# A change to a kernel

A Trainium2 kernel in raw Bass. Each change is traced through the code before it is run; then its result is given, and at the end why.

## The inputs

From the reference program:

~~~python
D_MODEL = 1024
BATCH = 1
SEQ = 512
DEPTH = 1
HG_HEADS = 4
HG_KDIM = 128
HG_VDIM = 128
HG_WIDTH = HG_HEADS * HG_KDIM
HG_CHUNK = 64
ATT_GROUPS = ((128, 1), (512, 4), (2048, 16))
ATT_HEADS_PER_GROUP = 4
ATT_HEAD_DIM = 128
N_ATT_HEADS = ATT_HEADS_PER_GROUP * len(ATT_GROUPS)
ATT_QKV_WIDTH = N_ATT_HEADS * ATT_HEAD_DIM
ATT_WIDTH = ATT_HEADS_PER_GROUP * ATT_HEAD_DIM
ATT_BLOCK = 128
ALIBI_MAX = 8.0
COL_WIDTHS = (HG_WIDTH, HG_WIDTH, HG_HEADS * HG_VDIM, HG_HEADS * HG_VDIM,
              ATT_QKV_WIDTH, ATT_QKV_WIDTH, ATT_QKV_WIDTH, D_MODEL, D_MODEL)
IN_COLS = sum(COL_WIDTHS)
D_FF = 2816
CONV_W = 3
N_MOD = 6
EPS = 1e-6
kernel_name = "hybrid_hgrn2_dilated_attn_convffn_adaln"
_drawn_inputs = setup_inputs
def setup_inputs(seed: int = 0) -> dict:
    key = jax.random.key(seed)
    ks = jax.random.split(key, 18)
    nrm = jax.random.normal
    f32 = jnp.float32
    D = D_MODEL
    return {
        "x": nrm(ks[0], (BATCH, SEQ, D), f32),
        "c": nrm(ks[1], (BATCH, D), f32),
        "w_ada": nrm(ks[2], (DEPTH, D, N_MOD * D), f32) * (0.5 * D ** -0.5),
        "b_ada": nrm(ks[3], (DEPTH, N_MOD * D), f32) * 0.01,
        "g_norm_mix": 1.0 + 0.02 * nrm(ks[4], (DEPTH, D), f32),
        "w_in": nrm(ks[5], (DEPTH, D, IN_COLS), f32) * D ** -0.5,
        "lb_logits": 0.1 * nrm(ks[6], (DEPTH + 1, HG_WIDTH), f32),
        "g_hg_norm": 1.0 + 0.02 * nrm(ks[7], (DEPTH, HG_HEADS, HG_VDIM), f32),
        "w_branch_a": nrm(ks[8], (DEPTH, HG_HEADS * HG_VDIM, D), f32) * (HG_HEADS * HG_VDIM) ** -0.5,
        "w_branch_b": nrm(ks[9], (DEPTH, ATT_WIDTH, D), f32) * ATT_WIDTH ** -0.5,
        "w_out": nrm(ks[10], (DEPTH, D, D), f32) * D ** -0.5,
        "g_norm_ffn": 1.0 + 0.02 * nrm(ks[11], (DEPTH, D), f32),
        "w_up": nrm(ks[12], (DEPTH, D, 2 * D_FF), f32) * D ** -0.5,
        "conv_w": nrm(ks[13], (DEPTH, CONV_W, D_FF), f32) * CONV_W ** -0.5,
        "conv_b": 0.01 * nrm(ks[14], (DEPTH, D_FF), f32),
        "w_down": nrm(ks[15], (DEPTH, D_FF, D), f32) * D_FF ** -0.5,
        "g_final": 1.0 + 0.02 * nrm(ks[16], (D,), f32),
    }
def setup_inputs(seed=0):
    import zlib
    import numpy as np
    out = dict(_drawn_inputs(seed))
    spreads = {}
    factors = {'b_ada': 3.143,
     'g_norm_mix': 4.412,
     'lb_logits': 8.0,
     'g_hg_norm': 7.074,
     'g_norm_ffn': 13.767,
     'conv_b': 39.059,
     'g_final': 8.287}
    for name, (base, spread) in spreads.items():
        noise = np.random.default_rng([zlib.crc32(name.encode()), seed]).standard_normal(out[name].shape)
        drawn = base * np.exp(spread * noise) if base else spread * noise
        out[name] = __import__('jax').numpy.asarray(drawn.astype(out[name].dtype))
    for name, factor in factors.items():
        out[name] = (out[name] * factor).astype(out[name].dtype)
    return out
~~~

## The kernel

This version passes the check below. Parts that the changes do not touch are left out, as marked.

~~~python
from contextlib import ExitStack
import numpy as np
import concourse.bass as bass
from concourse import mybir
F32 = mybir.dt.float32
F32R = mybir.dt.float32r
I8 = mybir.dt.int8
ALU = mybir.AluOpType
ACT = mybir.ActivationFunctionType
AX_X = mybir.AxisListType.X
P = 128
D = 1024
S = 512
KT = D // P
TT = S // P
HEADS = 4
E_DIM = 128
CHUNK = 64
NCHUNK = S // CHUNK
HW = HEADS * 128
GROUPS = ((128, 1), (512, 4), (2048, 16))
NG = len(GROUPS)
ORDER = tuple(min(d, 4) for _, d in GROUPS)
D_FF = 2816
FT = D_FF // P
EPS = 1e-6
SCALE = float(E_DIM) ** -0.5
FAR = 1e36
KB = 1024
PAIRS = 2 * NG
U_HQ, U_HF, U_HI = 0, 2, 4
U_PAIR = 6
U_HG = U_PAIR + 3 * PAIRS
U_GA = U_HG + 2
U_GB = U_GA + 4
U_A = U_GB + 4
U_B = U_A + 2
U_OUT = U_B + 2
U_UP = U_OUT + 4
U_DOWN = U_UP + FT
N_UNITS = U_DOWN + FT // 2
C_HG, C_AQ = 3 * HW, 4 * HW
C_AK, C_AV = C_AQ + NG * HW, C_AQ + 2 * NG * HW
C_GATES = C_AQ + 3 * NG * HW
LEVELS = 6
SLOT_DIAG = 4
SLOT_LEVEL = 6
SLOT_KDT, SLOT_UPD, SLOT_O, SLOT_SS = 12, 13, 15, 16
SLOT_STAT = U_PAIR + 3 * PAIRS + 2
SLOT_BC = SLOT_STAT + 3
SLOT_ROW = U_A
MOD_FIRST = 8
MOD_KTS = 5
START = (("ada", 0), ("x", 0), ("ada", 4), ("xn", 0), ("unit", 0), ("ada", 1), ("h", 0), ("ada", 5), ("unit", 1),
         ("ada", 2), ("h", 1), ("ada", 6), ("ada", 3), ("h", 2), ("ada", 7), ("h", 3), ("unit", 2))
MOD_SLOT, MOD_TWICE = 17, (19, 20, 22, 23, 26)
MOD_UNITS = {}
for _u in range(MOD_SLOT, MOD_SLOT + 11):
    _n = MOD_FIRST + sum(len(v) for v in MOD_UNITS.values())
    MOD_UNITS[_u] = tuple(range(_n, _n + (2 if _u in MOD_TWICE else 1)))
START_ADA = [n for step, n in START if step == "ada"]
def pair(p):
    g = p // 2
    return g, 2 * (p % 2), ORDER[g]
def score_banks(p):
    return 2 if p // 2 == 0 else 1
def plan_banks():
    uses, table, turn = [0] * 8, {}, {"gemm": 0, "small": 0, "start": 0, "fourth": 0}
    def use(name, pool):
        banks = {"gemm": (0, 1, 2), "small": (3, 4, 5, 6, 7), "start": (3, 4, 5, 6), "fourth": (7,)}[pool]
        b = banks[turn[pool] % len(banks)]
        turn[pool] += 1
        table[name] = (b, uses[b])
        uses[b] += 1
    use("vec", "start")
    for k in range(2):
# ... lines 77 to 99 left out
def tiles_of(u):
    if U_HI <= u < U_PAIR or (U_PAIR <= u < U_HG and (u - U_PAIR) % 3 == 2) or U_A <= u < U_UP:
        return 4
    return 2
# ... lines 104 to 138 left out
BANKS = plan_banks()
BLOCKS0 = [(0, 0), (1, 0), (1, 1), (2, 1), (2, 2), (3, 2), (3, 3)]
BLOCKS1 = [(i, i) for i in range(TT)]
def blocks_of(p):
    return BLOCKS0 if p // 2 == 0 else BLOCKS1
def block_bank(p, n):
    if p // 2 == 0:
        return (0, n * P) if n < 3 else (1, (n - 3) * P)
    return 0, n * P
def layer_kernel(nc, x, c, w_ada, b_ada, g_norm_mix, w_in, lb_logits, g_hg_norm, w_branch_a, w_branch_b, w_out,
                 g_norm_ffn, w_up, conv_w, conv_b, w_down, g_final, out):
    with ExitStack() as ctx:
        BASE = 16512
        def at(name, kb, shape, dt=F32):
            return nc.alloc_sbuf_tensor_at(name, shape, dt, offset=BASE + int(kb * KB))
        raw = [at(f"w_raw{i}", 120 + 8 * i, [P, 2048]) for i in range(2)]
        whi = [at(f"w_hi{i}", 136 + 8 * i, [P, 2048], F32R) for i in range(2)]
        wlo = [at(f"w_lo{i}", 152 + 8 * i, [P, 2048], F32R) for i in range(2)]
        whi.append(at("w_hi_2", 64, [P, 2048], F32R))
        wlo.append(at("w_lo_2", 72, [P, 2048], F32R))
        h_hi = at("h_hi", 168, [P, KT, S], F32R)
        h_lo = at("h_lo", 184, [P, KT, S], F32R)
        x_in = at("x_in", 0, [P, TT, D])
        xn_in = at("xn_in", 16, [P, TT, D])
        ada = [at(f"ada{i}", 32 + 8 * i, [P, KT, 256]) for i in range(MOD_FIRST)]
        part = at("part", 96, [P, 4, 256])
        h_tmp = at("h_tmp", 100, [P, 4, S])
# ... lines 166 to 216 left out
        def small(name, cols, rows=P, dt=F32):
            nonlocal off
            t = at(name, off, [rows, cols], dt)
            off += -(-cols * 4 // 32) * 32 / KB
            return t
# ... lines 222 to 239 left out
        gp = small("gp", 16)
        ssq = small("ssq", 12)
        ssp = small("ssp", 16)
        rstd = small("rstd", 12)
        nmax = small("nmax", 48)
        ssum = small("ssum", 48)
        mx = small("mx", 8)
        eglast = small("eglast", 32)
        epsc = small("epsc", 1)
        mhalf = small("mhalf", 4)
        pick = small("pick", HEADS, HEADS, F32R)
        inv = at("inv", 62, [HEADS, S])
        assert BASE + off * KB <= nc.sbuf_usable_end, off
        B_ADA, G_MIX, G_FFN, G_HG, LB, C_ = 0, 48, 56, 64, 68, 76
        bank = [ctx.enter_context(nc.psum_tensor(f"bank{i}", [P, 512], F32)) for i in range(8)]
        def sem(name):
            return ctx.enter_context(nc.semaphore(name))
        full = [sem(f"bank_full{b}") for b in range(8)]
        free = [sem(f"bank_free{b}") for b in range(8)]
        raw_in = [sem(f"raw_in{i}") for i in range(2)]
        hi_done = sem("hi_done")
        lo_done = sem("lo_done")
        down_used = sem("down_used")
        x_in_s = [sem(f"x_landed{t}") for t in range(TT)]
        x_again = sem("x_again")
        vec_in = sem("vec_in")
        ada_in = [sem(f"ada_in{i}") for i in range(MOD_FIRST)]
        ada2_in = [sem(f"ada2_in{i}") for i in range(2)]
        part_done = sem("part_done")
        scaled_done = sem("scaled_done")
        rest_done = sem("rest_done")
        mod1_done = sem("mod1_done")
        part_chain = [sem("part_chain0"), sem("part_chain1")]
        gf_in = sem("gf_in")
        masks_done = sem("masks_done")
        consts = sem("consts")
        dchain = sem("dve_chain")
        glast_done = sem("glast_done")
        pchain = sem("pool_chain")
        csig_done, csilu_done, lbd_done = sem("csig_done"), sem("csilu_done"), sem("lbd_done")
        lb_done = sem("lb_done")
        sq_done = sem("sq_done")
        rstd_done = sem("rstd_done")
# ... lines 283 to 305 left out
        def claim(eng, name):
            b, n = BANKS[name]
            if n:
                eng.wait_ge(free[b], n)
            return bank[b]
        def filled(ins, name):
            ins.then_inc(full[BANKS[name][0]], 1)
        def ready(eng, name):
            b, n = BANKS[name]
            eng.wait_ge(full[b], n + 1)
            return bank[b]
        def release(ins, name):
            ins.then_inc(free[BANKS[name][0]], 1)
        def evacuated(eng, name):
            b, n = BANKS[name]
            eng.wait_ge(free[b], n + 1)
        def scaled_before(n):
            return START_ADA.index(n) * (KT - MOD_KTS)
        def h_part(which, k):
            return h_tmp[:, k % 4, :] if which == 0 else h_tmp2[k // 2 % 2][:, k % 2, :]
        def cols_of(w, c0):
            return w[0][:, bass.ds(c0, 256)].rearrange("(k p) c -> p k c", p=P)
        def unit_source(u):
            if u < U_PAIR:
                return cols_of(w_in, 256 * u)
            if u < U_HG:
                p, what = divmod(u - U_PAIR, 3)
                return cols_of(w_in, (C_AQ, C_AK, C_AV)[what] + 256 * p)
            if u < U_GA:
                return cols_of(w_in, C_HG + 256 * (u - U_HG))
            if u < U_A:
                return cols_of(w_in, C_GATES + 256 * (u - U_GA))
            if u < U_OUT:
                w, j = (w_branch_a, u - U_A) if u < U_B else (w_branch_b, u - U_B)
                return w[0][:, 512 * j:512 * j + 512].rearrange("(k p) c -> p k c", p=P)
            return cols_of(w_out, 256 * (u - U_OUT))
# ... lines 342 to 345 left out
        def _(sp):
            def rows(dst, r0, src, n):
                sp.dma_start(dst[r0:r0 + n, :], src).then_inc(vec_in, 16)
            rows(vec_rows, C_, c.rearrange("b (k p) -> (b k) p", p=P), 8)
            rows(vec_rows, B_ADA, b_ada.rearrange("l (k p) -> (l k) p", p=P), 48)
            rows(vec_rows, G_MIX, g_norm_mix.rearrange("l (k p) -> (l k) p", p=P), 8)
            rows(vec_rows, G_FFN, g_norm_ffn.rearrange("l (k p) -> (l k) p", p=P), 8)
            rows(vec_rows, G_HG, g_hg_norm.rearrange("l h p -> (l h) p"), 4)
            rows(vec_rows, LB, lb_logits.rearrange("l (k p) -> (l k) p", p=P), 8)
            rows(conv_rows, 0, conv_w.rearrange("l j (k p) -> (l j k) p", p=P), 66)
            rows(conv_rows, 66, conv_b.rearrange("l (k p) -> (l k) p", p=P), 22)
            def load_unit(u, src, slot):
                if not isinstance(u, int) or u >= 2:
                    sp.wait_ge(hi_done, u - 1)
                    sp.wait_ge(lo_done, u - 1)
                width = src.shape[2]
                sp.dma_start(raw[slot][:, :].rearrange("p (k c) -> p k c", c=width), src).then_inc(raw_in[slot], 16)
            for step, n in START:
                if step == "x":
                    for t in range(TT):
                        sp.dma_start(x_in[:, t, :], x_tok[:, t, :]).then_inc(x_in_s[t], 16)
                if step == "ada":
                    sp.dma_start(ada[n][:, :, :], cols_of(w_ada, 256 * n)).then_inc(ada_in[n], 16)
                if step == "unit":
                    load_unit(n, unit_source(n), n % 2)
            for u in range(U_UP):
                if u == U_B + 2:
                    ready(sp, ("g", U_B - 1, 3))
                    sp.wait_ge(yblo_done, HEADS)
                    sp.dma_start(x1[:, :, :], x_tok).then_inc(x_again, 16)
                    sp.dma_start(gf_row[:, :], g_final.rearrange("(a d) -> a d", a=1).broadcast_to([P, D])).then_inc(gf_in, 16)
                if u >= 3:
                    load_unit(u, unit_source(u), u % 2)
                if u == MOD_SLOT:
                    ready(sp, ("o", HEADS - 1))
                for n in MOD_UNITS.get(u, ()):
                    if n >= MOD_FIRST + 2:
                        sp.wait_ge(part_done, n - 1)
                    sp.dma_start(ada2[n % 2][:, :, :], cols_of(w_ada, 256 * n)).then_inc(ada2_in[n % 2], 16)
            with sp.Fori(0, FT // 2) as i:
                load_unit(2 * i + U_UP, cols_of(w_up, i * 256), 0)
                load_unit(2 * i + U_UP + 1, cols_of(w_up, i * 256 + D_FF), 1)
            def down_rows(i):
                return w_down[0][bass.ds(i * 256, 256), :].rearrange("(k p) c -> p k c", p=P)
            with sp.Fori(0, FT // 4) as i:
                load_unit(2 * i + U_DOWN, down_rows(2 * i), 0)
                load_unit(2 * i + U_DOWN + 1, down_rows(2 * i + 1), 1)
            load_unit(N_UNITS - 1, down_rows(FT // 2 - 1), 0)
            pieces = [(t, slice(0, D)) for t in range(TT - 1)] + [(TT - 1, slice(512 * i, 512 * i + 512)) for i in range(2)]
            for i, (t, cols) in enumerate(pieces):
                if t < TT - 2:
                    sp.wait_ge(y_done, t + 1)
                else:
                    sp.wait_ge(y_last[i - (TT - 2)], 1)
                sp.dma_start(out_tok[:, t, cols], x1[:, t, cols]).then_inc(out_done, 16)
            sp.wait_ge(out_done, 16 * (TT + 1))
        @block.gpsimd
        def _(pool):
            n_chain = [0]
            def link(ins):
                n_chain[0] += 1
                ins.then_inc(pchain, 1)
                pool.wait_ge(pchain, n_chain[0])
            def select(t, pattern, base, mult, op=ALU.is_ge, fill=0.0):
                link(pool.affine_select(out=t, in_=t, compare_op=op, fill=fill, base=base, pattern=pattern,
                                        channel_multiplier=mult))
# ... lines 412 to 416 left out
            def inverse_root(first, n):
                cols = slice(first, first + n)
                link(pool.tensor_scalar(rstd[:, cols], ssq[:, cols], 1.0 / D, EPS, ALU.mult, ALU.add))
                pool.tensor_tensor(rstd[:, cols], rstd[:, cols], mhalf[:, 0:n], ALU.pow).then_inc(rstd_done, 1)
            def build_distances():
                link(pool.memset(diag[:, :], 1.0))
                select(diag[:, :].rearrange("p (a t) -> p a t", a=4), [[0, 4], [1, P]], 0, -1, ALU.is_equal)
                for dist, n in ((dist0, 2), (dist1, 1)):
                    link(pool.iota(dist[:, :], [[-1, n * P]], base=(n - 1) * P, channel_multiplier=1,
                                   allow_small_or_imprecise_dtypes=True))
                    select(dist[:, :], [[-1, n * P]], (n - 1) * P, 1, fill=FAR)
                    if n == 2:
                        select(dist[:, :], [[1, n * P]], 0, -1, fill=FAR)
                pool.iota(dint[:, :], [[-1, P]], base=P, channel_multiplier=1).then_inc(consts, 1)
            def build_masks(levels):
                for j in levels:
                    half = 1 << j
                    nb = P // (2 * half)
                    m = masks[:, j, :].rearrange("p (rep blk tok) -> p rep blk tok", rep=4, blk=nb)
                    link(pool.memset(masks[:, j, :], 1.0))
                    select(m, [[0, 4], [-2 * half, nb], [0, half]], 0, 1)
                    pool.affine_select(out=m, in_=m, compare_op=ALU.is_ge, fill=0.0, base=half - 1,
                                       pattern=[[0, 4], [2 * half, nb], [0, half]],
                                       channel_multiplier=-1).then_inc(masks_done, 1)
            def low_h(which, k):
                pool.wait_ge(h_hi_done, which * KT + k + 1)
                pool.tensor_tensor(h_lo[:, k, :], h_part(which, k), h_hi[:, k, :].bitcast(F32),
                                   ALU.subtract).then_inc(h_lo_done[1], 1)
            def low_part(u, slot, parts=None):
                parts = slot if parts is None else parts
                pool.wait_ge(hi_done, u + 1)
                pool.tensor_tensor(wlo[parts][:, :], raw[slot][:, :], whi[parts][:, :].bitcast(F32),
                                   ALU.subtract).then_inc(lo_done, 1)
            for step, n in START:
                if step == "ada":
                    unit = ada[n]
                    for k in range(MOD_KTS + 1, KT):
                        pool.wait_ge(scaled_done, scaled_before(n) + k - MOD_KTS + 1)
                        ins = pool.tensor_tensor(unit[:, MOD_KTS, :], unit[:, MOD_KTS, :], unit[:, k, :], ALU.add)
                        if k < KT - 1:
                            link(ins)
                    ins.then_inc(rest_done, 1)
                if step == "x":
                    pool.wait_ge(sq_done, TT)
                    inverse_root(0, TT)
                if step == "unit" and n == 1:
                    pool.wait_ge(lo_done, 1)
                    low_part(1, 1)
                if step == "h":
                    low_h(0, 2 * n + 1)
            low_part(2, 0, parts=2)
            build_distances()
            for u in range(3, 6):
                low_part(u, u % 2)
                build_masks((2 * u - 6, 2 * u - 5))
            with pool.Fori(0, U_UP // 2 - 3) as i:
                low_part(2 * i + 6, 0)
                low_part(2 * i + 7, 1)
            low_part(U_UP, 0)
            pool.wait_ge(ssq_done, 1)
            inverse_root(TT, TT)
            for k in range(1, KT, 2):
                low_h(1, k)
            low_part(U_UP + 1, 1)
            with pool.Fori(0, (N_UNITS - U_UP) // 2 - 1) as i:
                low_part(2 * i + U_UP + 2, 0)
                low_part(2 * i + U_UP + 3, 1)
            low_part(N_UNITS - 1, 0)
            for t in range(TT):
                if t < TT - 2:
                    if t == 0:
                        pool.wait_ge(gf_in, 16)
                    pool.wait_ge(x2_done, 2 * t + 2)
                    pool.tensor_tensor(xg[:, t, :], x1[:, t, :], gf_row[:, :], ALU.mult).then_inc(xg_done, 1)
                pool.wait_ge(sq_done, TT + 2 * t + 2)
                col = 2 * TT + t
                link(pool.tensor_tensor(ssq[:, col:col + 1], ssp[:, 2 * t:2 * t + 1], ssp[:, 2 * t + 1:2 * t + 2], ALU.add))
                inverse_root(col, 1)
        @block.scalar
        def _(act):
            def high_part(slot, landed, parts=None):
                act.wait_ge(raw_in[slot], landed)
                parts = slot if parts is None else parts
                act.activation(whi[parts][:, :], raw[slot][:, :], ACT.Copy).then_inc(hi_done, 1)
            def unit_high(u):
                if u > U_DOWN + 1:
                    act.wait_ge(down_used, u - 1 - U_DOWN)
                elif u == 2:
                    act.wait_ge(part_done, 4)
                elif u > 2:
                    ready(act, ("g", u - 2, tiles_of(u - 2) - 1))
                high_part(u % 2, 16 * (u // 2 + 1), 2 if u == 2 else None)
            evacuated(act, "vec")
            act.activation(csig[:, :], vec[:, C_:C_ + 8], ACT.Sigmoid).then_inc(csig_done, 1)
            act.wait_ge(lbd_done, 1)
            act.activation(lb[:, :], lbd[:, :], ACT.Sigmoid).then_inc(lb_done, 1)
            def first_h(j):
                act.wait_ge(mod1_done, j + 1)
                for k in (2 * j, 2 * j + 1):
                    b = ready(act, ("xT", 0, k))
                    if k >= 4:
                        act.wait_ge(h_lo_done[k % 2], (k - 4) // 2 + 1)
                    release(act.activation(h_part(0, k), b[:, :], ACT.Identity, scale=a1[:, k:k + 1],
                                           bias=mod[:, k:k + 1]), ("xT", 0, k))
                for k in (2 * j, 2 * j + 1):
                    evacuated(act, ("xT", 0, k))
                    act.activation(h_hi[:, k, :], h_part(0, k), ACT.Copy).then_inc(h_hi_done, 1)
            act.wait_ge(consts, 1)
            act.activation(pick[:, :], ident[0:HEADS, 0:HEADS], ACT.Copy).then_inc(pick_done, 1)
            act.wait_ge(csilu_done, 1)
            for step, n in START:
                if step == "ada":
                    act.wait_ge(ada_in[n], 16)
                    for k in range(MOD_KTS, KT):
                        act.activation(ada[n][:, k, :], ada[n][:, k, :], ACT.Copy,
                                       scale=csilu[:, k:k + 1]).then_inc(scaled_done, 1)
                if step == "x":
                    for t in range(TT):
                        act.wait_ge(x_in_s[t], 16)
                        act.activation(squares[:, t, :], x_in[:, t, :], ACT.Square,
                                       accum_out=ssq[:, t:t + 1]).then_inc(sq_done, 1)
                if step == "xn":
                    act.wait_ge(rstd_done, 1)
                    for t in range(TT // 2):
                        act.activation(xn_in[:, t, :], x_in[:, t, :], ACT.Copy, scale=rstd[:, t:t + 1]).then_inc(xn_done[0], 1)
                if step == "unit":
                    unit_high(n)
                if step == "h":
                    first_h(n)
            def small_results(u):
                if u == SLOT_DIAG:
                    act.wait_ge(f_done, HEADS)
                    act.activation(hp[:, :, :], hp[:, :, :], ACT.Ln).then_inc(logf_done, 1)
                if SLOT_LEVEL <= u < SLOT_LEVEL + LEVELS:
                    level_exp(u - SLOT_LEVEL)
                if u == SLOT_KDT:
                    act.wait_ge(p_done, LEVELS)
                    act.activation(dec[:, :, :], hp[:, :, :], ACT.Exp).then_inc(eg_done, 1)
                    g_last = hp[:, :, :].rearrange("p h (c t) -> p (h c) t", t=CHUNK)[:, :, CHUNK - 1]
                    act.activation(eglast[:, :], g_last, ACT.Exp).then_inc(glast_done, 1)
                    act.wait_ge(kdif_done, 1)
                    act.activation(dec[:, :, :], dec[:, :, :], ACT.Exp).then_inc(ke_done, 1)
                if u == SLOT_KDT + 1:
                    b = ready(act, ("kdT", TT - 1))
                    release(act.activation(kd[:, TT - 1, :], b[:, :], ACT.Copy), ("kdT", TT - 1))
                if u == SLOT_O + 1:
                    for h in range(HEADS):
                        b = ready(act, ("o", h))
                        release(act.activation(o_sb[:, h, :], b[:, :], ACT.Copy), ("o", h))
                if u == SLOT_SS + 1:
                    for h in range(HEADS):
# ... lines 568 to 590 left out
                if SLOT_BC < u <= SLOT_BC + HEADS:
                    h = u - SLOT_BC - 1
                    act.wait_ge(ybfull_done, h + 1)
                    act.activation(yb_hi[:, h, :], og[:, 0, h, :], ACT.Copy).then_inc(ybhi_done, 1)
                if u in (SLOT_ROW + 1, SLOT_ROW + 2):
                    w = u - SLOT_ROW - 1
                    if w == 1:
                        act.wait_ge(yblo_done, HEADS)
                    for i in range(2):
                        b = ready(act, ("row", w, i))
                        row = (g1_row, g2_row)[w]
                        release(act.activation(row[:, 512 * i:512 * i + 512], b[:, :], ACT.Copy), ("row", w, i))
            def level_exp(j):
                half = 1 << j
                pv = hp[:, :, :].rearrange("p h (blk pos tok) -> p (h blk) pos tok", pos=2, tok=half)
                dv = dec[:, :, :].rearrange("p h (blk pos tok) -> p (h blk) pos tok", pos=2, tok=half)
                act.wait_ge(d1_done, j + 1)
                act.activation(dv[:, :, 1, :], pv[:, :, 1, :], ACT.Exp)
                act.activation(dv[:, :, 0, :], dv[:, :, 0, :], ACT.Exp).then_inc(e_done, 1)
            def softmax_exp(p):
                g, h0, _ = pair(p)
                for hh in range(2):
                    act.wait_ge(nmax_done, 2 * p + hh + 1)
                    at_ = 0
                    for q in range(TT):
                        n = sum(b[0] == q for b in blocks_of(p)) * P
                        col = (g * TT + q) * HEADS + h0 + hh
                        ins = act.activation(prob[:, hh, at_:at_ + n], prob[:, hh, at_:at_ + n], ACT.Exp, scale=SCALE,
                                             bias=nmax[:, col:col + 1], accum_out=ssum[:, col:col + 1])
                        at_ += n
                    ins.then_inc(prob_done, 1)
            def copy_probT(p, hh):
                for j in range(score_banks(p)):
                    b = ready(act, ("T", p, hh, j))
                    n = sum(block_bank(p, i)[0] == j for i in range(len(blocks_of(p)))) * P
                    release(act.activation(probT[:, hh, 3 * P * j:3 * P * j + n], b[:, 0:n], ACT.Copy), ("T", p, hh, j))
            def scatter_o(p, hh):
                g, h0, d = pair(p)
                b = ready(act, ("O", p, hh))
                release(act.activation(og[:, g, h0 + hh, :].rearrange("p (l res) -> p res l", res=d),
                                    b[:, :].rearrange("p (res l) -> p res l", res=d), ACT.Copy), ("O", p, hh))
            def gather_row(dst, name, g):
                d = ORDER[g]
                b = ready(act, (name, g))
                release(act.activation(dst[:, g, :].rearrange("p (l res) -> p res l", res=d),
                                    b[0:HEADS, :].rearrange("p (res l) -> p res l", res=d), ACT.Copy), (name, g))
            def evacuate(u):
                if u < U_HI:
# ... lines 639 to 658 left out
                elif U_HG <= u < U_GA:
# ... lines 660 to 665 left out
                    for t in range(2):
                        h = 2 * (u - U_HG) + t
                        act.wait_ge(yfull_done, h + 1)
                        act.activation(ya_hi[:, h, :], yh[:, h, :], ACT.Copy).then_inc(yahi_done, 1)
                elif U_GA <= u < U_A:
                    dst, u0 = (sga, U_GA) if u < U_GB else (sgb, U_GB)
# ... lines 672 to 676 left out
                elif U_B <= u < U_OUT:
                    if u == U_B:
                        act.wait_ge(yblo_done, HEADS)
                    for t in range(4):
                        f = 4 * (u - U_B) + t
                        act.wait_ge(mfull_done, f + 1)
                        act.activation(m_hi[:, f, :], sgb[:, f, :], ACT.Copy).then_inc(mhi_done, 1)
                elif u >= U_OUT:
                    v = u - U_OUT
# ... lines 686 to 700 left out
            for k in range(KT):
                evacuated(act, ("xT", 1, k))
                act.activation(h_hi[:, k, :], h_part(1, k), ACT.Copy).then_inc(h_hi_done, 1)
            high_part(1, 8 * (U_UP + 2))
            CW = convc[:, :]
            with act.Fori(0, FT // 2) as i:
# ... lines 707 to 715 left out
                for t in range(2):
                    act.wait_ge(free[2 + t], BANKS[f"val{t}"][1] + 1 + i)
                    act.activation(act_hi[:, bass.ds(2 * i + t, 1), :].rearrange("p a s -> p (a s)"), gelu[:, t, :],
                                   ACT.Copy).then_inc(ahi_done, 1)
                high_part(1, 8 * (U_UP + 4) + 16 * i)
            for u in range(U_DOWN + 2, N_UNITS):
                unit_high(u)
            def scaled_out(t, cols, landed):
                act.wait_ge(rstd_done, 3 + t)
                act.activation(x1[:, t, cols], xg[:, t, cols], ACT.Copy,
                               scale=rstd[:, 2 * TT + t:2 * TT + t + 1]).then_inc(landed, 1)
            for t in range(TT):
                for half in range(2):
# ... lines 729 to 739 left out
        def _(pe):
            def mm(o, lhsT, rhs, start=True, stop=True, **kw):
                return pe.matmul(o, lhsT, rhs, start=start, stop=stop, **kw)
            def transpose(o, i):
                return pe.transpose(o, i, ident[0:i.shape[0], 0:i.shape[0]])
# ... lines 745 to 749 left out
            def modulation(b, col, n, sums):
                pe.wait_ge(part_done, n + 1)
                for t in range(2):
                    ins = mm(b[:, col + t:col + t + 1], sums[:, t * P:(t + 1) * P], ones[:, 0:1])
                return ins
            def transposed_h(which, k):
# ... lines 756 to 766 left out
                filled(ins, ("xT", which, k))
            def unit_parts(u, slot, width):
                pe.wait_ge(lo_done, u + 1)
                return [w[slot][:, :].rearrange("p (k c) -> p k c", c=width) for w in (whi, wlo)]
            def three_passes(o, lhs, rhs, k, last_k, start=None, skip=False):
                for i, (a, bb) in enumerate(((0, 0), (0, 1), (1, 0))):
                    ins = mm(o, lhs[a], rhs[bb], start=(k == 0 and i == 0) if start is None else start and i == 0,
                             stop=k == last_k and i == 2, skip_group_check=skip)
                return ins
            def feature_tile(o, parts, c0, acts, kts=KT):
                for k in range(kts):
                    ins = three_passes(o, [w[:, k, c0:c0 + P] for w in parts], [a[:, k, :] for a in acts], k, kts - 1)
                return ins
            def token_tile(o, parts, acts, tokens, kts=range(KT)):
                for k in kts:
                    if acts[0] is m_hi:
                        pe.wait_ge(mlo_done, k + 1)
                    ins = three_passes(o, [tokens(a[:, k, :]) for a in acts], [w[:, k, :] for w in parts], k, KT - 1)
                return ins
            def plain_tokens(t):
                return lambda a: a[:, t * P:(t + 1) * P]
            def dilated_tokens(t, d):
                if d == 1:
                    return plain_tokens(t)
                return lambda a: a.rearrange("p (l res) -> p res l", res=d)[:, t, :]
# ... lines 792 to 831 left out
            def small(u):
# ... lines 833 to 842 left out
                if SLOT_LEVEL <= u < SLOT_LEVEL + LEVELS:
# ... lines 844 to 846 left out
                    for h in range(HEADS):
                        b = claim(pe, ("lev", j, h))
                        for t in range(TT):
                            tok = slice(t * P, (t + 1) * P)
                            ins = mm(b[:, tok], z[:, h, tok], z[:, h, tok])
                        filled(ins, ("lev", j, h))
# ... lines 853 to 859 left out
                if u in (SLOT_UPD, SLOT_UPD + 1):
                    for c in (range(4) if u == SLOT_UPD else range(4, NCHUNK - 1)):
                        t, rows = c // 2, slice(64 * (c % 2), 64 * (c % 2) + 64)
                        evacuated(pe, ("kdT", t))
                        b = claim(pe, ("upd", c))
# ... lines 865 to 867 left out
                if u == SLOT_O:
# ... lines 869 to 873 left out
                    for h in range(HEADS):
                        b = claim(pe, ("o", h))
                        for t in range(TT):
                            tok = slice(t * P, (t + 1) * P)
                            mm(b[:, tok], hv[:, t, h * P:(h + 1) * P], scT[:, h, tok], start=t == 0, stop=False,
                               skip_group_check=True)
                        for c in range(1, NCHUNK):
                            st = st_a[:, c - 1, :] if c < 5 else st_b[:, c - 5, :]
                            tok = slice(c // 2 * P, c // 2 * P + P)
                            ins = mm(b[:, tok], st[:, h * P:(h + 1) * P], (zz[0], q_odd)[c % 2][:, h, tok], start=False,
                                     stop=c == NCHUNK - 1, skip_group_check=True)
# ... lines 885 to 932 left out
                    pe.wait_ge(pick_done, 1)
                    for g in range(NG):
                        b = claim(pe, ("bc", h, g))
                        rows = pick[:, h:h + 1].broadcast_to([HEADS, P])
                        mm(b[:, :], rows, wg_hi[:, g, :], stop=False)
                        filled(mm(b[:, :], rows, wg_lo[:, g, :], start=False), ("bc", h, g))
                if u in (SLOT_ROW, SLOT_ROW + 1):
                    w = u - SLOT_ROW
                    pe.wait_ge(gp_done, 1)
                    for i in range(2):
                        b = claim(pe, ("row", w, i))
                        for k in range(4):
                            n = 8 * w + 4 * i + k
                            ins = transpose(b[:, k * P:(k + 1) * P], gp[:, n:n + 1].broadcast_to([P, P]))
                        filled(ins, ("row", w, i))
                if u in MOD_UNITS:
                    b = claim(pe, ("mod2", u))
                    for i, n in enumerate(MOD_UNITS[u]):
                        ins = modulation(b, 2 * i, n, part2[n % 4])
                    filled(ins, ("mod2", u))
            def growing_products(j, u):
                parts = unit_parts(u, u, 256)
                for t in range(2):
                    b = claim(pe, ("g", u, t)) if j == 0 else bank[BANKS["g", u, t][0]]
                    for k in (2 * j, 2 * j + 1):
                        if t == 0:
                            pe.wait_ge(h_lo_done[k % 2], k // 2 + 1)
                        ins = three_passes(b[:, :], [w[:, k, t * P:(t + 1) * P] for w in parts],
                                           [a[:, k, :] for a in (h_hi, h_lo)], k, KT - 1, skip=True)
                    if j == KT // 2 - 1:
                        filled(ins, ("g", u, t))
            for k in range(2):
                transposed_h(0, k)
            for j in range(KT // 2):
                b = claim(pe, ("mod1", j))
                for i in range(2):
                    n = 2 * j + i
                    ins = modulation(b, 2 * i, n, part[:, n % 4, :])
                filled(ins, ("mod1", j))
                if j:
                    growing_products(j - 1, 0)
                    growing_products(j - 1, 1)
                if j < KT // 2 - 1:
# ... lines 976 to 985 left out
            with pe.Fori(0, FT // 2) as i:
                for half, name in enumerate(("gate", "val")):
                    parts = unit_parts(2 * i + U_UP + half, half, 256)
                    two = [BANKS[f"{name}{t}"] for t in range(2)]
                    if name == "gate":
                        for bk, n in two:
                            pe.wait_ge(free[bk], i + n)
                        for k in range(KT):
                            pe.wait_ge(h_lo_done[k % 2], KT // 2 + k // 2 + 1)
                            for t, (bk, _) in enumerate(two):
                                ins = three_passes(bank[bk][:, :], [a[:, k, t * P:(t + 1) * P] for a in parts],
                                                   [a[:, k, :] for a in (h_hi, h_lo)], k, KT - 1, skip=True)
                                if k == KT - 1:
                                    ins.then_inc(full[bk], 1)
                        continue
                    for t, (bk, n) in enumerate(two):
                        pe.wait_ge(free[bk], i + n)
                        feature_tile(bank[bk][:, :], parts, t * P, (h_hi, h_lo)).then_inc(full[bk], 1)
            for i in range(FT // 2):
                u = U_DOWN + i
                parts = unit_parts(u, u % 2, 1024)
                pe.wait_ge(alo_done, 2 * i + 2)
                for t in range(TT):
                    tok = slice(t * P, (t + 1) * P)
                    for half in range(2):
                        if i == 0:
                            claim(pe, ("y", t, half))
                        for kk in range(2):
                            k = 2 * i + kk
                            ins = three_passes(bank[2 * t + half][:, :], [a[:, k, tok] for a in (act_hi, act_lo)],
                                               [w[:, kk, half * 512:half * 512 + 512] for w in parts], k, FT - 1)
                        if i == FT // 2 - 1:
                            filled(ins, ("y", t, half))
# ... lines 1019 to 1021 left out
        def _(dve):
            n_chain = [0]
            def link(ins):
                n_chain[0] += 1
                ins.then_inc(dchain, 1)
                dve.wait_ge(dchain, n_chain[0])
# ... lines 1028 to 1030 left out
            release(dve.tensor_copy(convc[:, :], b[:, 84:172]), "vec")
            tt(lbd[:, :], vec[:, LB:LB + 4], vec[:, LB + 4:LB + 8], ALU.subtract).then_inc(lbd_done, 1)
            dve.wait_ge(csig_done, 1)
            tt(csilu[:, :], csig[:, :], vec[:, C_:C_ + 8], ALU.mult).then_inc(csilu_done, 1)
            dve.wait_ge(lb_done, 1)
            link(ts(oml[:, :], lb[:, :], -1.0, 1.0, ALU.mult, ALU.add))
            n_part = [0, 0]
            def partial_sums(unit, sums, kts=KT, rest=0):
                dve.wait_ge(csilu_done, 1)
                for k in range(kts):
                    dst = sums if k % 2 == 0 else unit[:, 1, :]
                    sc = csilu[:, k:k + 1]
                    if k >= 2:
                        dve.wait_ge(part_chain[k % 2], n_part[k % 2])
                        ins = stt(dst, unit[:, k, :], sc, dst, ALU.mult, ALU.add)
                    else:
                        ins = ts(dst, unit[:, k, :], sc, None, ALU.mult)
                    ins.then_inc(part_chain[k % 2], 1)
                    n_part[k % 2] += 1
                for i in range(2):
                    dve.wait_ge(part_chain[i], n_part[i])
                ins = tt(sums, sums, unit[:, 1, :], ALU.add)
                if rest:
                    link(ins)
                    dve.wait_ge(rest_done, rest)
                    ins = tt(sums, sums, unit[:, kts, :], ALU.add)
                ins.then_inc(part_done, 1)
            def low_h(which, k):
                dve.wait_ge(h_hi_done, which * KT + k + 1)
                tt(h_lo[:, k, :], h_part(which, k), h_hi[:, k, :].bitcast(F32), ALU.subtract).then_inc(h_lo_done[0], 1)
            for j in range(KT // 2):
                for i in range(2):
                    n = j + i * KT // 2
                    dve.wait_ge(ada_in[n], 16)
                    if j >= 2:
                        ready(dve, ("mod1", j - 2))
                    partial_sums(ada[n], part[:, (2 * j + i) % 4, :], MOD_KTS, START_ADA.index(n) + 1)
                    if i == 0 and j:
                        low_h(0, 2 * j - 2)
                    elif i == 0:
                        dve.wait_ge(rstd_done, 1)
                        for t in range(TT // 2, TT):
                            dve.wait_ge(x_in_s[t], 16)
                            ts(xn_in[:, t, :], x_in[:, t, :], rstd[:, t:t + 1], None, ALU.mult).then_inc(xn_done[1], 1)
                b = ready(dve, ("mod1", j))
                cols, scales = slice(2 * j, 2 * j + 2), slice(KT + 2 * j, KT + 2 * j + 2)
                tt(mod[:, cols], b[:, 0:2], vec[:, B_ADA + 2 * j:B_ADA + 2 * j + 2], ALU.add)
                release(tt(mod[:, scales], b[:, 2:4], vec[:, B_ADA + KT + 2 * j:B_ADA + KT + 2 * j + 2], ALU.add), ("mod1", j))
                evacuated(dve, ("mod1", j))
                stt(a1[:, cols], mod[:, scales], 1.0, vec[:, G_MIX + 2 * j:G_MIX + 2 * j + 2], ALU.add,
                    ALU.mult).then_inc(mod1_done, 1)
                if j == 0:
                    dve.wait_ge(hi_done, 1)
                    tt(wlo[0][:, :], raw[0][:, :], whi[0][:, :].bitcast(F32), ALU.subtract).then_inc(lo_done, 1)
            low_h(0, KT - 2)
            def make_h():
                for k in range(KT):
                    b = ready(dve, ("xT", 1, k))
                    if k >= 5 and k % 2:
                        dve.wait_ge(h_lo_done[1], KT // 2 + (k - 4) // 2 + 1)
                    release(ts(h_part(1, k), b[:, :], a2[:, k:k + 1], mod[:, 24 + k:25 + k], ALU.mult, ALU.add),
                            ("xT", 1, k))
                    if k % 2:
                        low_h(1, k - 1)
            def small_results(u):
                if u == SLOT_DIAG:
                    dve.wait_ge(consts, 2)
                    link(ts(dint[:, :], dint[:, :], 3, None, ALU.bitwise_and))
                    link(ts(dist2[:, :], dint[:, :], FAR, None, ALU.mult))
                    tt(dist2[:, :], dist2[:, :], dist1[:, :], ALU.add)
                if u == 0:
                    dve.memset(scT[:, :, :], 0.0)
                if u - 1 in MOD_UNITS:
                    units = MOD_UNITS[u - 1]
                    b = ready(dve, ("mod2", u - 1))
                    cols = slice(2 * units[0], 2 * units[-1] + 2)
                    release(tt(mod[:, cols], b[:, 0:2 * len(units)], vec[:, cols], ALU.add), ("mod2", u - 1))
                if u == max(MOD_UNITS) + 1:
# ... lines 1109 to 1121 left out
                if u == SLOT_KDT:
# ... lines 1123 to 1125 left out
                    dc = dec[:, :, :].rearrange("p h (c t) -> p (h c) t", t=CHUNK)
                    tt(dc, pc[:, :, CHUNK - 1:CHUNK].broadcast_to([P, HEADS * NCHUNK, CHUNK]), pc, ALU.subtract).then_inc(kdif_done, 1)
                    dve.wait_ge(ke_done, 1)
                    tt(zz[1][:, :, :], hk[:, :, :], dec[:, :, :], ALU.mult).then_inc(kdec_done, 1)
# ... lines 1130 to 1168 left out
            def level_scores(j):
                half = 1 << j
                m = masks[:, j, :].rearrange("p (blk tok) -> p blk tok", tok=half)
                dve.wait_ge(masks_done, j + 1)
                for h in range(HEADS):
                    b = ready(dve, ("lev", j, h))
                    second = [a.rearrange("p (blk pos tok) -> p blk pos tok", pos=2, tok=half)[:, :, 1, :]
                              for a in (scT[:, h, :], b[:, :])]
                    release(dve.copy_predicated(second[0], m, second[1]), ("lev", j, h))
            def level_factors(j):
# ... lines 1179 to 1185 left out
                total = v["p"][:, :, 0, half - 1:half].broadcast_to([P, HEADS * S // (2 * half), half])
                tt(v["d"][:, :, 0, :], total, v["p"][:, :, 0, :], ALU.subtract).then_inc(d1_done, 1)
                dve.wait_ge(e_done, j + 1)
                tt(v["z"][:, :, 1, :], v["q"][:, :, 1, :], v["d"][:, :, 1, :], ALU.mult)
# ... lines 1190 to 1239 left out
            def group_weights():
# ... lines 1241 to 1257 left out
                link(dve.tensor_copy(wg_hi[:, :, :], m_row[:, :, :]))
                tt(wg_lo[:, :, :], m_row[:, :, :], wg_hi[:, :, :].bitcast(F32), ALU.subtract).then_inc(crow_done, 1)
            def merge_groups(h):
                for g in range(NG):
                    b = ready(dve, ("bc", h, g))
                    release(tt(og[:, g, h, :], og[:, g, h, :], b[:, :], ALU.mult), ("bc", h, g))
                for g in range(NG):
                    evacuated(dve, ("bc", h, g))
                link(tt(og[:, 0, h, :], og[:, 0, h, :], og[:, 1, h, :], ALU.add))
                tt(og[:, 0, h, :], og[:, 0, h, :], og[:, 2, h, :], ALU.add).then_inc(ybfull_done, 1)
                dve.wait_ge(ybhi_done, h + 1)
                tt(yb_lo[:, h, :], og[:, 0, h, :], yb_hi[:, h, :].bitcast(F32), ALU.subtract).then_inc(yblo_done, 1)
            def evacuate(u):
                if u < U_HF:
# ... lines 1272 to 1301 left out
                elif u < U_GA:
# ... lines 1303 to 1309 left out
                    for t in range(2):
                        h = 2 * (u - U_HG) + t
                        dve.wait_ge(yahi_done, h + 1)
                        tt(ya_lo[:, h, :], yh[:, h, :], ya_hi[:, h, :].bitcast(F32), ALU.subtract).then_inc(yalo_done, 1)
                elif U_A <= u < U_B:
                    for t in range(4):
# ... lines 1316 to 1322 left out
                elif U_B <= u < U_OUT:
                    for t in range(4):
# ... lines 1325 to 1329 left out
                        dve.wait_ge(mhi_done, f + 1)
                        tt(m_lo[:, f, :], sgb[:, f, :], m_hi[:, f, :].bitcast(F32), ALU.subtract).then_inc(mlo_done, 1)
                elif u >= U_OUT:
                    if u == U_OUT:
# ... lines 1334 to 1366 left out
            CW = convc[:, :]
            with dve.Fori(0, FT // 2) as i:
# ... lines 1369 to 1382 left out
                for t in range(2):
                    dve.wait_ge(ahi_done, 2 * i + t + 1)
                    hi = act_hi[:, bass.ds(2 * i + t, 1), :].rearrange("p a s -> p (a s)")
                    lo = act_lo[:, bass.ds(2 * i + t, 1), :].rearrange("p a s -> p (a s)")
                    tt(lo, gelu[:, t, :], hi.bitcast(F32), ALU.subtract).then_inc(alo_done, 1)
            dve.wait_ge(gf_in, 16)
            for i in range(2):
# ... lines 1390 to 1402 left out
_INS = ["x", "c", "w_ada", "b_ada", "g_norm_mix", "w_in", "lb_logits", "g_hg_norm", "w_branch_a", "w_branch_b",
        "w_out", "g_norm_ffn", "w_up", "conv_w", "conv_b", "w_down", "g_final"]
_OUT = ((1, 512, 1024), "float32")
def kernel(**inputs):
# ... lines 1407 to 1410 left out
    for name in _INS:
        a = np.ascontiguousarray(inputs[name])
        arrays[f"in_{name}_dram"] = a
        args.append(nc.dram_tensor(f"in_{name}_dram", a.shape, mybir.dt.from_np(a.dtype), kind="ExternalInput").ap())
    shape, dtype = _OUT
    args.append(nc.dram_tensor("out_dram", shape, mybir.dt.from_np(np.dtype(dtype)), kind="ExternalOutput").ap())
# ... lines 1417 to 1420 left out
~~~

## The check

Each version is built for the chip and then run in the instruction-level simulator with its race detector on. The run must end, and the outputs must be finite and agree with the reference within bounds. A version can fail by a data race, a semaphore race, a deadlock, NaN or inf, wrong values, a read of memory that it has not written, or a refusal by the build. The simulator fills memory that was never written with NaN and refuses most reads of bytes that still belong to an earlier tile. The race detector takes semaphore waits and drains, with what follows from them, as order. Queue order serves between TensorE's matmuls and transposes, except in the row-tile case below; on another engine it does not order a compute instruction's write after an earlier compute instruction's read, whatever the distance. It also counts as data races, when nothing orders them, two engines on one PSUM bank and 32-partition quadrant, reads included; two matmuls from different row tiles of one tiling mode into one bank and quadrant; and two Pool instructions in which different Q7 cores both read or both write the same 16 partitions, the cores being counted from each operand's start partition. A wait on an engine's compute instruction covers its earlier compute instructions. Most reads of SBUF or PSUM bytes last written under another tensor's name are refused, padding included.

## Change 1, to the kernel above

~~~diff
--- before.py
+++ after.py
@@ -51,8 +51,8 @@
 SLOT_ROW = U_A
 MOD_FIRST = 8
 MOD_KTS = 5
-START = (("ada", 0), ("x", 0), ("ada", 4), ("xn", 0), ("unit", 0), ("ada", 1), ("h", 0), ("ada", 5), ("unit", 1),
-         ("ada", 2), ("h", 1), ("ada", 6), ("ada", 3), ("h", 2), ("ada", 7), ("h", 3), ("unit", 2))
+START = (("ada", 0), ("x", 0), ("xn", 0), ("ada", 4), ("share", 0), ("ada", 1), ("h", 0), ("ada", 5), ("share", 1),
+         ("ada", 2), ("h", 1), ("ada", 6), ("share", 2), ("ada", 3), ("h", 2), ("ada", 7), ("share", 3), ("h", 3), ("unit", 2))
 MOD_SLOT, MOD_TWICE = 17, (19, 20, 22, 23, 26)
 MOD_UNITS = {}
 for _u in range(MOD_SLOT, MOD_SLOT + 11):
@@ -258,6 +258,8 @@
         free = [sem(f"bank_free{b}") for b in range(8)]
         raw_in = [sem(f"raw_in{i}") for i in range(2)]
         hi_done = sem("hi_done")
+        share_in = [sem(f"share_in{j}") for j in range(KT // 2)]
+        hi_share, lo_share = sem("hi_share"), sem("lo_share")
         lo_done = sem("lo_done")
         down_used = sem("down_used")
         x_in_s = [sem(f"x_landed{t}") for t in range(TT)]
@@ -366,6 +368,10 @@
                         sp.dma_start(x_in[:, t, :], x_tok[:, t, :]).then_inc(x_in_s[t], 16)
                 if step == "ada":
                     sp.dma_start(ada[n][:, :, :], cols_of(w_ada, 256 * n)).then_inc(ada_in[n], 16)
+                if step == "share":
+                    for u in range(2):
+                        sp.dma_start(raw[u][:, 512 * n:512 * n + 512].rearrange("p (k c) -> p k c", c=256),
+                                     unit_source(u)[:, 2 * n:2 * n + 2, :]).then_inc(share_in[n], 16)
                 if step == "unit":
                     load_unit(n, unit_source(n), n % 2)
             for u in range(U_UP):
@@ -459,9 +465,15 @@
                 if step == "x":
                     pool.wait_ge(sq_done, TT)
                     inverse_root(0, TT)
-                if step == "unit" and n == 1:
-                    pool.wait_ge(lo_done, 1)
-                    low_part(1, 1)
+                if step == "share":
+                    for u in range(2):
+                        cols = slice(512 * n, 512 * n + 512)
+                        if n < KT // 2 - 1:
+                            pool.wait_ge(hi_share, 2 * n + u + 1)
+                        else:
+                            pool.wait_ge(hi_done, u + 1)
+                        pool.tensor_tensor(wlo[u][:, cols], raw[u][:, cols], whi[u][:, cols].bitcast(F32),
+                                           ALU.subtract).then_inc(lo_share if n < KT // 2 - 1 else lo_done, 1)
                 if step == "h":
                     low_h(0, 2 * n + 1)
             low_part(2, 0, parts=2)
@@ -495,7 +507,7 @@
         @block.scalar
         def _(act):
             def high_part(slot, landed, parts=None):
-                act.wait_ge(raw_in[slot], landed)
+                act.wait_ge(raw_in[slot], landed - 16)
                 parts = slot if parts is None else parts
                 act.activation(whi[parts][:, :], raw[slot][:, :], ACT.Copy).then_inc(hi_done, 1)
             def unit_high(u):
@@ -539,6 +551,12 @@
                     act.wait_ge(rstd_done, 1)
                     for t in range(TT // 2):
                         act.activation(xn_in[:, t, :], x_in[:, t, :], ACT.Copy, scale=rstd[:, t:t + 1]).then_inc(xn_done[0], 1)
+                if step == "share":
+                    act.wait_ge(share_in[n], 16 * 2)
+                    for u in range(2):
+                        cols = slice(512 * n, 512 * n + 512)
+                        act.activation(whi[u][:, cols], raw[u][:, cols],
+                                       ACT.Copy).then_inc(hi_share if n < KT // 2 - 1 else hi_done, 1)
                 if step == "unit":
                     unit_high(n)
                 if step == "h":
@@ -951,7 +969,11 @@
                         ins = modulation(b, 2 * i, n, part2[n % 4])
                     filled(ins, ("mod2", u))
             def growing_products(j, u):
-                parts = unit_parts(u, u, 256)
+                if j < KT // 2 - 1:
+                    pe.wait_ge(lo_share, 2 * j + u + 1)
+                else:
+                    pe.wait_ge(lo_done, u + 1)
+                parts = [w[u][:, :].rearrange("p (k c) -> p k c", c=256) for w in (whi, wlo)]
                 for t in range(2):
                     b = claim(pe, ("g", u, t)) if j == 0 else bank[BANKS["g", u, t][0]]
                     for k in (2 * j, 2 * j + 1):
@@ -1079,9 +1101,6 @@
                 evacuated(dve, ("mod1", j))
                 stt(a1[:, cols], mod[:, scales], 1.0, vec[:, G_MIX + 2 * j:G_MIX + 2 * j + 2], ALU.add,
                     ALU.mult).then_inc(mod1_done, 1)
-                if j == 0:
-                    dve.wait_ge(hi_done, 1)
-                    tt(wlo[0][:, :], raw[0][:, :], whi[0][:, :].bitcast(F32), ALU.subtract).then_inc(lo_done, 1)
             low_h(0, KT - 2)
             def make_h():
                 for k in range(KT):
~~~

### Trace

1. Hunks in order.
 - START: `("xn", 0)` moves ahead of `("ada", 4)`; units 0 and 1 become four "share" steps.
 - Semaphores: `share_in[0..3]`, `hi_share` and `lo_share` are added.
 - SP: each share issues two DMAs into 512 columns of `raw[0]` and `raw[1]`.
 - Pool: `wlo[u]` is built per share, replacing `low_part(1, 1)`.
 - `high_part`: the `raw_in` threshold drops by 16.
 - Scalar: `whi[u]` is built per share.
 - PE: `growing_products` waits on `lo_share`, or on `lo_done` for the last j.
 - Vector: the unit 0 low part is removed, with its `hi_done` wait.

2. START. The ada order is still 0, 4, 1, 5, 2, 6, 3, 7, so `START_ADA.index(n)`, `scaled_before` and the `rest_done` thresholds keep their values. With "xn" moved, Scalar waits `rstd_done` ≥ 1 right after the four squares. Pool reaches "x" after ada 0 only, and ada 0's scaling was issued by Scalar before the squares. Pool then waits `sq_done` ≥ 4 and runs `inverse_root`. No cycle arises there.

3. Share contents. `raw[u]` has 2048 columns as 8 k-tiles of 256. Share n holds columns 512n to 512n+511, k = 2n and 2n+1, and the source is `unit_source(u)[:, 2 * n:2 * n + 2, :]`. Shapes agree at [128, 2, 256]. Shares 0 to 3 cover 0–2047. `growing_products(j, u)` reads k in `(2 * j, 2 * j + 1)`, exactly share j.

4. Can the `share_in` wait pass early? Two DMAs add 16 each and the wait is for 32, the full sum, with one semaphore per share. The Trainium skill's DMA page says an intermediate value tells nothing about which bytes have landed; only the total is used here, so both pieces are present.

5. Counts on `hi_share`/`lo_share`. Share 0 gives 1 and 2, share 1 gives 3 and 4, share 2 gives 5 and 6. Pool waits `2 * n + u + 1`: for n=0, 1 and 2; for n=1, 3 and 4; for n=2, 5 and 6. PE waits the same numbers on `lo_share`. For share 3, Scalar brings `hi_done` to 1 and 2, and Pool waits `u + 1` and brings `lo_done` to 1 and 2. Each semaphore has one incrementing engine, in the same order as the thresholds. Unit 2 then makes `hi_done` 3, matching `low_part(2, 0, parts=2)`, which waits 3.

6. Do PE reads follow both writers? PE waits `lo_share` on Pool's subtraction, which itself waited for Scalar's `whi` copy of that share. So `wlo` and `whi` are both ordered. While PE reads share j, Scalar and Pool write other 512-column ranges, disjoint in bytes. For j=3, `lo_done` ≥ u+1 does the same; the printed lines stop before that call (lines 976 to 985 left out), and the function's own wait is what counts.

7. `raw_in` thresholds. Units 0 and 1 no longer increment it. Unit 2: 16·2−16 = 16, and its load is the first increment of `raw_in[0]`. Unit 3: 16 on `raw_in[1]`. U_UP is 42; `high_part(1, 8 * (U_UP + 2))` waits 352−16 = 336 = 21 loads, and the odd units 3 to 43 number 21. In the loop, `8 * (U_UP + 4) + 16 * i - 16` is 352 at i=0, the 22nd load, unit 45. Every printed wait goes through `high_part`, so the shift is uniform; any in lines 639 to 715 that are left out cannot be seen.

8. Overwriting `raw`. `load_unit(2)` waits `hi_done` ≥ 1 and `lo_done` ≥ 1. Are these now met before all of `raw[0]` has been read? The first `hi_done` is share 3, u=0, on Scalar after its three earlier shares; a wait on an engine's compute instruction covers its earlier compute instructions. Pool's `lo_done` 1 is likewise its last read of `raw[0]`. The earlier DMA writes are ordered too, since Scalar waited on every `share_in`. Unit 3 needs 2 and 2, which covers `raw[1]`.

9. Overwriting `whi`/`wlo`. Unit 2 uses set 2, over ada4 and ada5, guarded as before by `part_done` ≥ 4 (0, 4, 1, 5 done). Unit 3 into set 1 follows `ready(act, ("g", 1, 1))`, after PE's last read; PE had waited `lo_done` 2. Unit 4 into set 0 follows g 2, later in PE order. Pool's `low_part(3, 1)` waits `hi_done` 4, which inherits that order.

10. Earlier first use of `raw[1]`, `whi[1]`, `wlo[1]`. Before, the unit 1 load also had no SP wait (`u >= 2` only), so the DMA gains no new freedom. Scalar's write follows its own squares and xn steps, and `evacuated(act, "vec")` covers the vector-row phase. Pool's follows Scalar's. Overlapping allocations in lines 166 to 216 are not visible.

11. Deadlock search, first trips.
 - Vector j=0 needs `rest_done` 1 and 2 from ada 0 and 4, both before share 0. PE's mod1 0 then gives `mod1_done` 1.
 - Scalar: share 0 (needs DMA only), ada1, then h0 on `mod1_done` 1.
 - Pool: share 0, ada1, then h0 on `h_hi_done` 2.
 - Vector j=1: `rest_done` 3, `low_h(0, 0)` on h0, then ada5 behind h0 on Scalar and Pool.
 - PE: mod1 1 needs `part_done` 4; only then `growing_products(0, …)`, with `lo_share` 1 and 2 already possible.

12. Middle and last trips.
 - Scalar order: share 1, ada2, h1, ada6, share 2, ada3, h2, ada7, share 3, h3. No share waits on PE, Vector or Pool.
 - `growing_products(1, …)` needs `lo_share` 3 and 4 (Pool before ada2) and h_lo of k=2 and 3, which come from h1, resting on `mod1_done` 2.
 - h2's waits on `h_lo_done` 1 for k=4 and 5 were met by k=0 and 1. `growing_products(2, …)` needs 5 and 6, from share 2.
 - SP blocks on unit 2 until share 3 is finished for unit 0, but nothing in START after it is needed by share 3 or h3.

13. Removed Vector block. It supplied `lo_done` 1, now from Pool share 3. Its `hi_done` wait also ordered Vector after Scalar's early work; `low_h(0, 0)` waits `h_hi_done` 1, later on Scalar, and replaces that. The neighbours, the `a1` write and the next `partial_sums` into `part` slot 2, touch different bytes.

14. Legality. Scalar Copy into F32R and Pool subtract with `.bitcast(F32)` are the forms already used, only on 512 columns, all in SBUF at partition 0. Pool cores keep their own partitions. Six semaphores are added; the Trainium skill's limit of 256 per core is far from the printed declarations.

15. Forecast: a pass. The riskiest new access is PE reading `whi`/`wlo` share j while later shares are still being written; `pe.wait_ge(lo_share, 2 * j + u + 1)` with the disjoint columns closes it. The residual risk lies in left-out allocations and any direct `raw_in` wait.

Verdict before the run: it passes the check (chance of passing: 88 in 100).

### Result

The version passed the check.

## Why change 1 passed

A near version failed with a semaphore race:

~~~text
SemaphoreRace: Activation (I-667) waits for semaphore $116 raw_in0 >= 16, which can be met by SP (I-174) (incremented it to 16) and also by SP (I-186) (incremented it to 64): on hardware the wait may pass after either.
~~~

From that version to this one:

~~~diff
--- before.py
+++ after.py
@@ -259,4 +259,5 @@
         raw_in = [sem(f"raw_in{i}") for i in range(2)]
         hi_done = sem("hi_done")
+        share_in = [sem(f"share_in{j}") for j in range(KT // 2)]
         hi_share, lo_share = sem("hi_share"), sem("lo_share")
         lo_done = sem("lo_done")
@@ -371,5 +372,5 @@
                     for u in range(2):
                         sp.dma_start(raw[u][:, 512 * n:512 * n + 512].rearrange("p (k c) -> p k c", c=256),
-                                     unit_source(u)[:, 2 * n:2 * n + 2, :]).then_inc(raw_in[u], 16)
+                                     unit_source(u)[:, 2 * n:2 * n + 2, :]).then_inc(share_in[n], 16)
                 if step == "unit":
                     load_unit(n, unit_source(n), n % 2)
@@ -507,5 +508,5 @@
         def _(act):
             def high_part(slot, landed, parts=None):
-                act.wait_ge(raw_in[slot], landed + 16 * (KT // 2 - 1))
+                act.wait_ge(raw_in[slot], landed - 16)
                 parts = slot if parts is None else parts
                 act.activation(whi[parts][:, :], raw[slot][:, :], ACT.Copy).then_inc(hi_done, 1)
@@ -552,7 +553,7 @@
                         act.activation(xn_in[:, t, :], x_in[:, t, :], ACT.Copy, scale=rstd[:, t:t + 1]).then_inc(xn_done[0], 1)
                 if step == "share":
+                    act.wait_ge(share_in[n], 16 * 2)
                     for u in range(2):
                         cols = slice(512 * n, 512 * n + 512)
-                        act.wait_ge(raw_in[u], 16 * (n + 1))
                         act.activation(whi[u][:, cols], raw[u][:, cols],
                                        ACT.Copy).then_inc(hi_share if n < KT // 2 - 1 else hi_done, 1)
~~~

The riskiest point is how Scalar learns that a share has landed. Eight share DMAs are issued by SP with no wait between the shares of one slot.

In the near version all four shares of `raw[u]` incremented `raw_in[u]`, and Scalar waited `act.wait_ge(raw_in[u], 16 * (n + 1))`. Four pieces bring that semaphore to 64. The message names this pair: the wait for 16 can be met by the increment to 16 and by the one to 64. On the DMA page of the Trainium skill, two in-flight DMAs on one semaphore can fill a count before the earlier one has fully landed.

Here `then_inc(share_in[n], 16)` gives each share its own semaphore. `act.wait_ge(share_in[n], 16 * 2)` waits for everything ever added to it, one DMA for each unit, so no later share can meet the wait. The deciding rule is in the message; the skill page supports it.

`raw_in` then counts only whole units from unit 2, and `landed - 16` follows: unit 2 waits 32 − 16 = 16, its first load. Downstream, `lo_share` at `2 * j + u + 1` and `lo_done` at `u + 1` hold PE behind Pool and Scalar for every share.

The trace in hindsight. The forecast was right. Step 4 decided it: one semaphore per share and a wait for the full 32. It did not spell out that shares on one shared `raw_in[u]` would race, which the near run shows. The counts recompute: U_UP is 42, 352 − 16 = 336 is 21 loads, and `lo_share` runs 1 to 6. Steps 6, 7 and 10 left points to unprinted lines: the last `growing_products` call, any direct `raw_in` wait, and overlapping allocations. Step 15 repeats the last two. The pass settles these for the checker; behaviour on a chip is not run.

To carry over. When one load is split into several DMAs that are in flight together and used piece by piece, check that each piece has its own semaphore, waited to the full sum of its increments. Recount every later threshold on the semaphore that the split load no longer increments.
